# A change to a kernel

A Trainium2 kernel in raw Bass. Each change is traced through the code before it is run; then its result is given, and at the end why.

## The inputs

From the reference program:

~~~python
D_MODEL = 1024
BATCH = 1
SEQ = 512
DEPTH = 1
GRID_W = 64
CTX_LEN = 256
RET_HEADS = 4
RET_W = D_MODEL // 2
RET_HEAD_DIM = RET_W // RET_HEADS
MLSTM_HEADS = 4
MLSTM_W = D_MODEL // 2
MLSTM_HEAD_DIM = MLSTM_W // MLSTM_HEADS
MIX_W = RET_W + MLSTM_W
GATE_COLS = 4 * MLSTM_HEADS
IN_COLS = 4 * RET_W + 4 * MLSTM_W + GATE_COLS
CONV_W = 3
CHUNK = 128
ROPE_BASE = 10000.0
N_EXPERTS = 64
TOP_K = 8
N_GROUPS = 8
TOPK_GROUPS = 4
EXPERT_FF = 256
SHARED_FF = 256
ROUTED_SCALE = 2.5
EXPERT_BLOCK = 128
N_MOD = 6
EPS = 1e-6
kernel_name = 'hybrid_retention_mlstm_moe_dit_block'
_drawn_inputs = setup_inputs
def setup_inputs(seed: int = 0) -> dict:
    key = jax.random.key(seed)
    ks = jax.random.split(key, 24)
    f32 = jnp.float32
    def nrm(k, shape, scale):
        return jax.random.normal(k, shape, f32) * scale
    D = D_MODEL
    decay_base = jnp.asarray(np.log(-np.log(1.0 - 2.0 ** (-5.0 - np.arange(RET_HEADS)))), dtype=f32)
    fb = jnp.linspace(3.0, 6.0, MLSTM_HEADS, dtype=f32)
    zb = jnp.zeros((MLSTM_HEADS,), f32)
    gate_base = jnp.stack([zb, fb, zb, fb])
    return {
        'x': nrm(ks[0], (BATCH, SEQ, D), 1.0),
        'c': nrm(ks[1], (BATCH, D), 1.0),
        'ctx': nrm(ks[2], (BATCH, CTX_LEN, D), 1.0),
        'c_ctx': nrm(ks[3], (D,), 1.0),
        'w_mod': nrm(ks[4], (DEPTH, D, N_MOD * D), D ** -0.5),
        'b_mod': nrm(ks[5], (DEPTH, N_MOD * D), 0.02),
        'norm_g': 1.0 + nrm(ks[6], (DEPTH, 4, D), 0.05),
        'w_in': nrm(ks[7], (DEPTH, D, IN_COLS), D ** -0.5),
        'ret_log_decay': decay_base[None, None, :] + nrm(ks[8], (DEPTH, 2, RET_HEADS), 0.1),
        'ret_norm_g': 1.0 + nrm(ks[9], (DEPTH, RET_W), 0.05),
        'mlstm_conv_w': nrm(ks[10], (DEPTH, CONV_W, 2 * MLSTM_W), CONV_W ** -0.5),
        'mlstm_conv_b': nrm(ks[11], (DEPTH, 2 * MLSTM_W), 0.02),
        'mlstm_gate_b': gate_base[None] + nrm(ks[12], (DEPTH, 4, MLSTM_HEADS), 0.1),
        'mlstm_norm_g': 1.0 + nrm(ks[13], (DEPTH, MLSTM_W), 0.05),
        'w_out': nrm(ks[14], (DEPTH, MIX_W, D), MIX_W ** -0.5),
        'w_router': nrm(ks[15], (DEPTH, D, N_EXPERTS), D ** -0.5),
        'router_bias': nrm(ks[16], (DEPTH, N_EXPERTS), 0.01),
        'w_gate': nrm(ks[17], (DEPTH, N_EXPERTS, D, EXPERT_FF), D ** -0.5),
        'w_up': nrm(ks[18], (DEPTH, N_EXPERTS, D, EXPERT_FF), D ** -0.5),
        'w_down': nrm(ks[19], (DEPTH, N_EXPERTS, EXPERT_FF, D), EXPERT_FF ** -0.5),
        'ws_gate': nrm(ks[20], (DEPTH, D, SHARED_FF), D ** -0.5),
        'ws_up': nrm(ks[21], (DEPTH, D, SHARED_FF), D ** -0.5),
        'ws_down': nrm(ks[22], (DEPTH, SHARED_FF, D), SHARED_FF ** -0.5),
    }
def setup_inputs(seed=0):
    import zlib
    import numpy as np
    out = dict(_drawn_inputs(seed))
    spreads = {}
    factors = {'mlstm_conv_b': 6.794}
    for name, (base, spread) in spreads.items():
        noise = np.random.default_rng([zlib.crc32(name.encode()), seed]).standard_normal(out[name].shape)
        drawn = base * np.exp(spread * noise) if base else spread * noise
        out[name] = jnp.asarray(drawn.astype(out[name].dtype))
    for name, factor in factors.items():
        out[name] = (out[name] * factor).astype(out[name].dtype)
    return out
~~~

## The kernel

This version passes the check below. Parts that the changes do not touch are left out, as marked.

~~~python
from contextlib import ExitStack
import numpy as np
import concourse.bass as bass
from concourse import mybir
F32 = mybir.dt.float32
I32 = mybir.dt.int32
U32 = mybir.dt.uint32
ALU = mybir.AluOpType
ACT = mybir.ActivationFunctionType
AX = mybir.AxisListType
P = 128
D = 1024
KD = D // P
SEQ, CTX = 512, 256
# ... lines 15 to 18 left out
CHUNKS = TL + TC
GRID_W = 64
NE, TOPK, NG = 64, 8, 8
FF = 256
ROUTED_SCALE = 2.5
EPS = 1e-6
SCALE = HD ** -0.5
BIG = 1e30
# ... lines 27 to 33 stand in the diff
TRASH = SEQ
CONST = {}
_at = 0
for _name, _n in [("ident", P), ("iota", P), ("iota64", P), ("ones", P), ("le", P), ("lt", P), ("relp", P), ("reln", P),
                  ("negf", P), ("negb", P), ("ge", P), ("p", 1), ("rp", 1), ("p1", 1), ("rp1", 1),
                  ("trash", 1), ("half", 1), ("slot", 1), ("tok1", TL), ("eps", 1), ("sel", H * P), ("cos", TL * 64), ("sin", TL * 64)]:
    CONST[_name] = (_at, _at + _n)
    _at += _n
NCONST = _at
def constants():
# ... lines 44 to 69 left out
    sel = np.zeros((P, H, P), np.float32)
    for h in range(H):
        sel[h, h] = 1.0
# ... lines 73 to 106 left out
NSLOT = 3
NBANK = 6
def build(nc, t, out, upto=5):
    ctx = ExitStack()
    with ctx:
        def sb(name, shape, dt=F32):
            return ctx.enter_context(nc.sbuf_tensor(name, shape, dt))
        def sem(name):
            return ctx.enter_context(nc.semaphore(name))
        h_dram = nc.dram_tensor("h_rows", (SEQ, D), F32, kind="Internal").ap()
        y_dram = nc.dram_tensor("y_rows", (SEQ + P, D), F32, kind="Internal").ap()
        m_dram = nc.dram_tensor("mod_rows", (4, D), F32, kind="Internal").ap()
        CT = sb("CT", [P, NCONST])
        X = sb("X", [P, TL, D])
        RING = sb("RING", [P, U * 6144])
# ... lines 122 to 134 left out
        RARG = sb("RARG", [P, 3, 8])
        RDEC = sb("RDEC", [P, 3, 8])
        DPB = sb("DPB", [P, H, 12])
        GB = sb("GB", [4, 4])
        MST = sb("MST", [4, 2, 8])
# ... lines 140 to 145 stand in the diff
            a, b = CONST[name]
            return CT[0:rows, a:b]
        def ring(a, n, rows=P):
            return RING[0:rows, a:a + n]
        def pr(a, n, rows=P):
            return PR[0:rows, a:a + n]
        def heads(ap, m=HD):
            return ap.rearrange("p (t h d) -> p t h d", h=H, d=m)
        ident = const("ident")
# ... lines 155 to 161 stand in the diff
        RK = heads(pr(0, 2048))
        RV = heads(pr(2048, 2048))
        MQT = pr(4096, 2048).rearrange("p (h n) -> p h n", h=H)
        MKT = pr(6144, 2048).rearrange("p (h n) -> p h n", h=H)
# ... lines 166 to 188 left out
        ld_const, ld_vec, ld_x, ld_xc, ld_wg = (sem(n) for n in ("ld_const", "ld_vec", "ld_x", "ld_xc", "ld_wg"))
        slab_ld = [sem(f"slab_ld{s}") for s in range(NSLOT)]
        ps_full = sem("ps_full")
        ps_free = [sem(f"ps_free{b}") for b in range(NBANK)]
        cc_ok, ss_ok, std_ok, xn_ok, moda_ok, silu_ok, rope_own = (sem(n) for n in (
            "cc_ok", "ss_ok", "std_ok", "xn_ok", "moda_ok", "silu_ok", "rope_own"))
        ld_small, rarg_ok, rdec_ok, em_ok, em_used = (sem(n) for n in (
            "ld_small", "rarg_ok", "rdec_ok", "em_ok", "em_used"))
        ms_st = [sem(f"ms_st{i}") for i in range(2)]
        dve_own, act_own, pool_own = (sem(n) for n in ("dve_own", "act_own", "pool_own"))
        def own(eng, s, count, ins):
            count[0] += 1
            ins.then_inc(s, 1)
            eng.wait_ge(s, count[0])
        dve_n, act_n, pool_n = [0], [0], [0]
        def evacuated(eng, n):
            eng.wait_ge(ps_free[n % NBANK], n // NBANK + 1)
# ... lines 206 to 209 left out
        with nc.Block() as block:
            @block.sync
            def _(sp):
                for name, rows, at_row in (("c", 8, 0), ("c_ctx", 8, 8), ("norm0", 8, 16), ("bmod0", 16, 24),
# ... lines 214 to 217 left out
                    sp.dma_start(VEC[at_row:at_row + rows, :], src.rearrange("(r n) -> r n", n=P)).then_inc(ld_vec, 16)
                sp.dma_start(CT[:, :], t["consts"]).then_inc(ld_const, 16)
                for n in range(SLABS):
                    slot = n % NSLOT
                    if n == 0:
                        sp.wait_ge(ps_full, 1)
                    if n >= NSLOT:
                        sp.wait_ge(ps_full, last_of_slab[n - NSLOT] + 1)
# ... lines 226 to 238 left out
            def _(act):
# ... lines 240 to 264 left out
                for n, (what, _, i) in enumerate(jobs):
                    bank = n % NBANK
                    full = PS[:, bank, :]
# ... lines 268 to 316 left out
            def _(dve):
                def o(ins):
                    own(dve, dve_own, dve_n, ins)
# ... lines 320 to 344 left out
                for n, (what, _, i) in enumerate(jobs):
                    bank = n % NBANK
                    full = PS[:, bank, :]
# ... lines 348 to 393 left out
            def _(pe):
                pe.wait_ge(ld_const, 16)
                pe.wait_ge(ld_vec, 16 * 6)
                for n, (what, s, i) in enumerate(jobs):
                    bank = n % NBANK
                    full = PS[:, bank, :]
# ... lines 400 to 503 left out
        with nc.Block() as block:
# ... lines 505 to 556 left out
            def _(dve):
                def o(ins):
                    own(dve, dve_own, dve_n, ins)
# ... lines 560 to 567 left out
                def row(a, d, pos):
                    lo, hi = pos * P, (pos + 1) * P
# ... lines 570 to 589 left out
                for n in range(UNITS):
                    s, d = divmod(n, 2)
                    lo = pos_of(n) * P
# ... lines 593 to 678 left out
            def _(pe):
# ... lines 680 to 684 left out
                for n in range(UNITS):
                    lo = (n % 2) * (CHUNKS * P) + pos_of(n) * P
# ... lines 687 to 693 left out
                for n in range(UNITS):
# ... lines 695 to 698 left out
                    if lat:
# ... lines 700 to 706 left out
                        lo = pos_of(n) * P
# ... lines 708 to 768 left out
        ZERO = pr(16384, 1024)
# ... lines 770 to 774 left out
        def rt(a, n):
            return pr(20504 + a, n)
# ... lines 777 to 786 left out
        GMK = rt(1060, 8)
        GNEG = rt(1068, 8)
        T8 = rt(1076, 8)
        WS = rt(1084, 2)
        CNT = rt(1090, 4)
# ... lines 792 to 799 stand in the diff
            "gated", "bn", "sd", "yn", "yTf", "yTo", "zf", "zo", "sq", "x1", "sq2", "hp", "hst", "hst2", "hTf", "hTo"))
        r_full, sc_ok, sg_full, su_full, ss_silu, hid_ok, sT_full, sT_out, sd_full, sd_out, y_st, zero_ok = (sem("c_" + n) for n in (
            "rf", "sc", "sgf", "suf", "silu", "hid", "sTf", "sTo", "sdf", "sdo", "yst", "zero"))
        y_st2 = sem("c_yst2")
        sc_done = sem("sc_done")
        msk_ok, rank_full, cnt_full, cmp_in, cmp_ok, list_full, pend_full, bl_ok = (sem("c_" + n) for n in (
# ... lines 806 to 833 left out
        with nc.Block() as block:
            @block.sync
            def _(sp):
                sp.dma_start(GAIN[:, 0:W], t["ret_norm_g"][0].partition_broadcast(P)).then_inc(ld_gain, 16)
                sp.dma_start(GAIN[:, W:2 * W], t["mlstm_norm_g"][0].partition_broadcast(P)).then_inc(ld_gain, 16)
                sp.dma_start(WO, t["w_out"][0].rearrange("(k p) n -> p k n", p=P)).then_inc(ld_wo, 16)
                for m in range(4):
                    sp.dma_start(BC[:, m], m_dram[m].partition_broadcast(P)).then_inc(ld_bc, 16)
                for dst, src in zip(FOLD, [t["b_mod"][0, (2 + m) * D:(3 + m) * D] for m in range(4)] + [t["norm_g"][0, m] for m in (1, 2, 3)]):
                    sp.dma_start(dst, src.partition_broadcast(P)).then_inc(ld_fold, 16)
                sp.dma_start(WR, t["w_router"][0].rearrange("(p k) n -> p k n", k=KD)).then_inc(ld_wr, 16)
                sp.dma_start(RB, t["router_bias"][0].partition_broadcast(P)).then_inc(ld_rb, 16)
                sp.dma_start(SHG, t["ws_gate"][0].rearrange("(p k) n -> p k n", k=KD)).then_inc(ld_sh, 16)
                sp.dma_start(SHU, t["ws_up"][0].rearrange("(p k) n -> p k n", k=KD)).then_inc(ld_sh, 16)
                sp.dma_start(SHD, t["ws_down"][0].rearrange("(p c) n -> p c n", c=2)).then_inc(ld_sh, 16)
                for i in range(TL):
                    sp.wait_ge(hp_ok, i + 1)
                    sp.dma_start(h_dram[i * P:(i + 1) * P, :], HP[:, i % 2]).then_inc(h_st_s[i % 2], 16)
                for i in range(TL):
                    sp.wait_ge(sd_out, 2 * i + 2)
                    sp.dma_start(y_dram[i * P:(i + 1) * P, :], SHY[:, i % 2]).then_inc(y_st_s[i % 2], 16)
                for s in h_st_s + y_st_s:
                    sp.wait_ge(s, 16 * TL // 2)
            @block.gpsimd
            def _(pool):
                pool.wait_ge(ld_gain, 32)
                for i in range(TL):
# ... lines 861 to 868 stand in the diff
                    return nc.scalar.activation(dst, src_ss, ACT.Sqrt, bias=const("eps"), scale=1.0 / D)
                def mixed(i):
                    act.wait_ge(bn_ok, i + 1)
                    nc.scalar.activation(MVR[:, :, 1], MVR[:, :, 1], ACT.Sqrt, bias=const("eps")).then_inc(sd_ok, 1)
# ... lines 873 to 892 left out
                nc.scalar.activation(SC, PS[:, 6, 0:TL * NE].rearrange("p (t e) -> p t e", t=TL), ACT.Sigmoid).then_inc(sc_ok, 1)
                for i in range(TL):
# ... lines 895 to 897 left out
                    nc.scalar.activation(SHS[:, i % 2], PS[:, 0, 0:FF], ACT.Silu).then_inc(ss_silu, 1)
                    act.wait_ge(sT_full, i + 1)
                    nc.scalar.copy(SHT[:, i % 2], PS[:, 4, 0:FF].rearrange("p (c n) -> p c n", c=2)).then_inc(sT_out, 1)
# ... lines 901 to 906 left out
            def _(dve):
                def o(ins):
                    own(dve, dve_own, dve_n, ins)
# ... lines 910 to 930 left out
                def residual(i):
# ... lines 932 to 935 left out
                    nc.vector.tensor_tensor(X[:, i], X[:, i], TB, ALU.add).then_inc(x1_ok, 1)
# ... lines 937 to 942 left out
                    nc.vector.tensor_tensor(HP[:, i % 2].rearrange("q (k p) -> q p k", k=KD), TB.rearrange("q (p k) -> q p k", k=KD),
                                            BC[:, 1].rearrange("q (p k) -> q p k", k=KD), ALU.add).then_inc(hp_ok, 1)
# ... lines 945 to 962 left out
                nc.vector.memset(ZERO, 0.0).then_inc(zero_ok, 1)
# ... lines 964 to 967 left out
                for i in range(TL):
# ... lines 969 to 972 left out
                    nc.vector.tensor_tensor(SHH[:, i % 2].rearrange("p (c n) -> p n c", c=2), SHS[:, i % 2].rearrange("p (n c) -> p n c", c=2),
                                            PS[:, 1, 0:FF].rearrange("p (n c) -> p n c", c=2), ALU.mult).then_inc(hid_ok, 1)
# ... lines 975 to 978 left out
                o(nc.vector.scalar_tensor_tensor(out=rk1, in0=rank, scalar=1.0, in1=MSK, op0=ALU.add, op1=ALU.mult))
                for l in range(LEVELS):
                    nc.vector.tensor_scalar(RWL[:, :, l, 0:NE, 0], rk1, 1.0 + l * P, None, ALU.subtract)
                    last = nc.vector.tensor_copy(RWL[:, :, l, 0:NE, 1], WGT)
# ... lines 983 to 989 stand in the diff
                                                   op0=ALU.is_gt, op1=ALU.add).then_inc(cmp_in, 1)
                    dve.wait_ge(cmp_in, l)
                dve.wait_ge(pend_full, 1)
                o(nc.vector.tensor_copy(PEND[0:NE], PS[0:NE, 7, 1:2]))
                o(nc.vector.tensor_scalar(CMP[0:NE, :], const("iota", NE)[:, 0:LIST], PEND[0:NE], None, ALU.is_ge))
                o(nc.vector.tensor_tensor(PEND[0:NE], PEND[0:NE], CNT[0:NE, 0:1], ALU.subtract))
# ... lines 996 to 1003 stand in the diff
                o(nc.vector.tensor_scalar(level, level, float(LEVELS - 1), None, ALU.min))
# ... lines 1005 to 1016 stand in the diff
                    nc.vector.tensor_copy(RHS[:, u, :, 2], const("tok1"))
            @block.tensor
            def _(pe):
                def transpose_y(i):
# ... lines 1021 to 1048 left out
                def shared(i):
# ... lines 1050 to 1055 left out
                    for bank, w, done in ((0, SHG, sg_full), (1, SHU, su_full)):
                        for k in range(KD):
                            last = nc.tensor.matmul(PS[:, bank, 0:FF], HT2[:, k, i * P:(i + 1) * P], w[:, k, :], start=k == 0, stop=k == KD - 1)
                        last.then_inc(done, 1)
# ... lines 1060 to 1094 left out
                        last = nc.tensor.matmul(out_i, const("lt" if j == i else "ones"), MSK[:, j], start=j == 0, stop=j == i)
                last.then_inc(rank_full, 1)
                for i in range(TL):
                    last = nc.tensor.matmul(PS[0:NE, 7, 0:1], MSK[:, i], const("ones")[:, 0:1], start=i == 0, stop=i == TL - 1)
                last.then_inc(cnt_full, 1)
                pe.wait_ge(cmp_in, LEVELS - 1)
                nc.tensor.matmul(PS[0:NE, 7, 1:2], const("le", NE)[:, 0:NE], CNT[0:NE, 0:1], start=True, stop=True).then_inc(pend_full, 1)
# ... lines 1102 to 1111 stand in the diff
        XBT = pr(3072, 1024 * U).rearrange("p (u k n) -> p u k n", u=U, k=KD)
        YB = pr(6144, 1024 * U).rearrange("p (u n) -> p u n", u=U)
        OH = pr(9216, 512).rearrange("p (t n) -> p t n", t=TL)
        SG = pr(14336, FF * U).rearrange("p (u n) -> p u n", u=U)
        HB = pr(15104, FF * U).rearrange("p (u n) -> p u n", u=U)
        HBT = pr(15872, FF * U).rearrange("p (u n) -> p u n", u=U)
        EQ = pr(16640, U)
        EQ2 = pr(16644, U)
        WSLOT = RING.rearrange("p (s n) -> p s n", n=2048)
        weights = [("w_gate", 0, "e (p k) n -> e p (k n)", KD), ("w_up", 2048, "e (p k) n -> e p (k n)", KD),
# ... lines 1122 to 1128 stand in the diff
        x_ld = [sem(f"x_ld{u}") for u in range(U)]
        gu_full = sem("e_guf")
        gu_arrived, down_arrived = sem("gu_arrived"), sem("down_arrived")
        act_round, dve_round, pe_round = (sem(n + "_round") for n in ("act", "dve", "pe"))
        rhs_ok, oh_ok, idx_full, eq_ok, idx_ok, xT_full, xT_out = (sem("e_" + n) for n in (
# ... lines 1134 to 1142 stand in the diff
                def load(m, e, u):
                    dst, src = ring(u * 6144 + weights[m][1], 2048), w_src[m][bass.ds(e, 1)]
                    if m < 2:
                        src = src.rearrange("e p n -> (e p) n")
# ... lines 1147 to 1177 stand in the diff
                    small = pool.snap(entry(pool, SMALLS, j, 1))
                    pool.wait_ge(idx_ok, v)
                    pool.sem_inc(gather_go, 1)
                    with pool.If(small > 0):
                        nc.gpsimd.indirect_dma_start(
                            out=XB[0:SMALL, u], out_offset=None, in_=h_dram,
                            in_offset=bass.IndirectOffsetOnAxis(ap=IDX[0:SMALL, u, 0:1], axis=0)).then_inc(x_ld[u], 16)
                    with pool.Else():
# ... lines 1186 to 1203 stand in the diff
                                    out=y_half, out_offset=bass.IndirectOffsetOnAxis(ap=IDX[:, u, 2:3], axis=0),
                                    in_=YB[:, u, 0:512], in_offset=None, compute_op=ALU.add).then_inc(sc_done, 16)
                            with pool.Else():
                                nc.gpsimd.indirect_dma_start(
# ... lines 1208 to 1238 stand in the diff
            def _(dve):
                def one_hot(j, u, v):
                    code = entry(dve, CODE, j, CODES * LEVELS - 1)
                    nc.vector.tensor_copy(RHS[:, u, :, 0:2], RWLc[:, :, bass.ds(code, 1), :].rearrange("p t c w -> p t (c w)")).then_inc(rhs_ok, 1)
                    small = entry(dve, SMALLS, j, 1)
                    slots = CT[:, bass.ds(small * P + CONST["iota"][0], P)]
                    dve.wait_ge(rhs_ok, v)
                    for c in range(TL):
                        ins = nc.vector.tensor_scalar(OH[:, c], slots, RHS[:, u, c, 0:1], None, ALU.is_equal)
                    ins.then_inc(oh_ok, 1)
                def indices(u, v):
# ... lines 1250 to 1288 stand in the diff
                                dve.wait_ge(y_full, i * U + (u + 2))
                                nc.vector.tensor_copy(YB[:, u, 512:1024], PS[:, 7, :]).then_inc(y_dve, 1)
                        dve.sem_inc(dve_round, 1)
# ... lines 1292 to 1297 stand in the diff
                    last.then_inc(idx_full, 1)
                def transpose_x(u, arrived):
                    pe.wait_ge(x_ld[u], arrived)
                    for k in range(KD):
                        last = nc.tensor.transpose(PS[:, 2 + k // 4, (k % 4) * P:(k % 4 + 1) * P], XB[:, u, k * P:(k + 1) * P], ident)
                    last.then_inc(xT_full, 1)
                def gate_up_small(u, s):
                    for k in range(KD):
                        for c in range(2):
                            last = nc.tensor.matmul(PS[c * SMALL:(c + 1) * SMALL, 0, 0:FF], XBT[:, u, k, 0:SMALL],
                                                    WSLOT[:, 3 * s:3 * s + 2, k * FF + c * P:k * FF + (c + 1) * P], start=k == 0, stop=k == KD - 1)
                    last.then_inc(gu_full, 1)
                def down_small(u, s):
                    for c in range(2):
                        for half in range(2):
# ... lines 1313 to 1323 stand in the diff
                        for u in range(U):
# ... lines 1325 to 1372 stand in the diff
        if upto == 4:
            return
        YL = ring(0, TL * D).rearrange("p (t n) -> p t n", t=TL)
        TB2 = pr(0, 2 * D).rearrange("p (b n) -> p b n", b=2)
        RF = pr(2 * D, 2 * TL).rearrange("p (t n) -> p t n", n=2)
        yl_ld = [sem(f"yl_ld{i}") for i in range(TL)]
        fin_sq, fin_sd, fin_ok, out_st = (sem(n) for n in ("fin_sq", "fin_sd", "fin_ok", "out_st"))
        with nc.Block() as block:
            @block.sync
            def _(sp):
                for i in range(TL):
                    sp.dma_start(YL[:, i], y_dram[i * P:(i + 1) * P, :]).then_inc(yl_ld[i], 16)
                for i in range(TL):
                    sp.wait_ge(fin_ok, i + 1)
                    sp.dma_start(out[0, i * P:(i + 1) * P, :], X[:, i]).then_inc(out_st, 16)
                sp.wait_ge(out_st, 16 * TL)
            @block.scalar
            def _(act):
                for i in range(TL):
# ... lines 1392 to 1396 left out
                    nc.scalar.activation(RF[:, i, 1:2], RF[:, i, 0:1], ACT.Sqrt, bias=const("eps"), scale=1.0 / D).then_inc(fin_sd, 1)
            @block.vector
            def _(dve):
                for i in range(TL):
# ... lines 1401 to 1404 left out
                    nc.vector.tensor_tensor(X[:, i], X[:, i], TB2[:, i % 2], ALU.add).then_inc(fin_ok, 1)
# ... lines 1406 to 1423 left out
~~~

## The check

Each version is built for the chip and then run in the instruction-level simulator with its race detector on. The run must end, and the outputs must be finite and agree with the reference within bounds. A version can fail by a data race, a semaphore race, a deadlock, NaN or inf, wrong values, a read of memory that it has not written, or a refusal by the build. The simulator fills memory that was never written with NaN and refuses most reads of bytes that still belong to an earlier tile. The race detector takes semaphore waits and drains, with what follows from them, as order. Queue order serves between TensorE's matmuls and transposes, except in the row-tile case below; on another engine it does not order a compute instruction's write after an earlier compute instruction's read, whatever the distance. It also counts as data races, when nothing orders them, two engines on one PSUM bank and 32-partition quadrant, reads included; two matmuls from different row tiles of one tiling mode into one bank and quadrant; and two Pool instructions in which different Q7 cores both read or both write the same 16 partitions, the cores being counted from each operand's start partition. A wait on an engine's compute instruction covers its earlier compute instructions. Most reads of SBUF or PSUM bytes last written under another tensor's name are refused, padding included.

## Change 1, to the kernel above

~~~diff
--- before.py
+++ after.py
@@ -27,7 +27,7 @@
 U = 3
 MAX_BLOCKS = NE + SEQ * TOPK // P - 1
 ITERS = -(-MAX_BLOCKS // U)
-LIST = U * ITERS + 2
+LIST = U * ITERS + 3
 CODES = NE + 1
 LEVELS = SEQ // P
 SMALL = P // 2
@@ -140,6 +140,7 @@
         DEN = sb("DEN", [P, 8])
         IDX = sb("IDX", [P, U, 3], U32)
         WCOL = sb("WCOL", [P, U, 1])
+        TOK = sb("TOK", [P, U, 1])
         RHS = sb("RHS", [P, U, TL, 3])
         PS = ctx.enter_context(nc.psum_tensor("PS", [P, 8, 512], F32))
         def const(name, rows=P):
@@ -155,7 +156,7 @@
         cos = const("cos").rearrange("p (t d) -> p t d", t=TL)
         sin = const("sin").rearrange("p (t d) -> p t d", t=TL)
         sel = const("sel").rearrange("p (h m) -> p h m", h=H)
-        BLI = CT[0:1, CONST["sel"][0]:CONST["sel"][0] + 4 * LIST + NE + 1].bitcast(I32)
+        BLI = CT[0:1, CONST["sel"][0]:CONST["sel"][0] + 4 * LIST + NE + 2].bitcast(I32)
         slab = [ring(s * 4096, 4096).rearrange("p (k n) -> p k n", k=KD) for s in range(NSLOT)]
         HT = ring(12288, 4096).rearrange("p (k n) -> p k n", k=KD)
         HTC = ring(16384, 2048).rearrange("p (k n) -> p k n", k=KD)
@@ -792,8 +793,8 @@
         PEND = rt(1096, 1)
         CMP = rt(1100, LIST)
         CMP2 = rt(1200, LIST)
-        BIGE = rt(1300, 1)
-        JST = rt(1302, 4 * LIST + 1 + NE)
+        NTOK = rt(1300, 1)
+        JST = rt(1302, 4 * LIST + 2 + NE)
         BLF = pr(19456, 6 * LIST, 1).rearrange("p (a n) -> p a n", a=6)
         ld_wo, ld_wr, ld_sh, ld_bc, ld_fold, ld_gain, ld_rb = (sem("ld_" + n) for n in ("wo", "wr", "sh", "bc", "fold", "gain", "rb"))
         gated, bn_ok, sd_ok, yn_ok, yT_full, yT_out, z_full, z_out, sq_ok, x1_ok, sq2_ok, hp_ok, h_st, h_st2, hT_full, hT_out = (sem("c_" + n) for n in (
@@ -861,8 +862,9 @@
                     nc.gpsimd.tensor_tensor(RG[:, i], RG[:, i], GAIN[:, 0:W], ALU.mult)
                     nc.gpsimd.tensor_tensor(MO[:, i], MO[:, i], GAIN[:, W:2 * W], ALU.mult).then_inc(gated, 1)
                 pool.wait_ge(zero_ok, 1)
-                pool.dma_start(y_dram[TRASH:TRASH + P, :], ZERO).then_inc(sc_done, 16)
-                pool.wait_ge(sc_done, 16)
+                for lo in (0, SMALL):
+                    pool.dma_start(y_dram[TRASH + lo:TRASH + lo + SMALL, :], ZERO[lo:lo + SMALL]).then_inc(sc_done, 16)
+                pool.wait_ge(sc_done, 32)
             @block.scalar
             def _(act):
                 def norm_std(i, dst, src_ss):
@@ -983,7 +985,7 @@
                 o(last)
                 dve.wait_ge(cnt_full, 1)
                 cnt = PS[0:NE, 7, 0:1]
-                nc.vector.tensor_scalar(BIGE[0:NE], cnt, float(SMALL), None, ALU.is_gt)
+                nc.vector.tensor_copy(NTOK[0:NE], cnt)
                 o(nc.vector.tensor_scalar(CNT[0:NE, 0:1], cnt, 0.0, None, ALU.is_gt))
                 for l in range(1, LEVELS):
                     nc.vector.scalar_tensor_tensor(out=CNT[0:NE, 0:1], in0=cnt, scalar=float(l * P), in1=CNT[0:NE, 0:1],
@@ -996,8 +998,8 @@
                 nc.vector.scalar_tensor_tensor(out=CMP2[0:NE, :], in0=const("iota", NE)[:, 0:LIST], scalar=PEND[0:NE], in1=CMP[0:NE, :],
                                                op0=ALU.is_ge, op1=ALU.subtract).then_inc(cmp_ok, 1)
                 dve.wait_ge(list_full, 1)
-                o(nc.vector.tensor_copy(JST[0:1, :], PS[0:1, 7, 2:3 + 4 * LIST + NE]))
-                e_j, st_j, big_j, slot_j = (JST[0:1, m * LIST:(m + 1) * LIST] for m in range(4))
+                o(nc.vector.tensor_copy(JST[0:1, :], PS[0:1, 7, 2:4 + 4 * LIST + NE]))
+                e_j, st_j, n_j, slot_j = (JST[0:1, m * LIST:(m + 1) * LIST] for m in range(4))
                 total = JST[0:1, 4 * LIST:4 * LIST + 1]
                 code, expert, small, slot, level, full = (BLF[:, m, :] for m in range(6))
                 o(nc.vector.tensor_tensor(level, const("iota", 1)[:, 0:LIST], st_j, ALU.subtract))
@@ -1005,12 +1007,13 @@
                 nc.vector.scalar_tensor_tensor(out=code, in0=level, scalar=float(CODES), in1=e_j, op0=ALU.mult, op1=ALU.add)
                 nc.vector.tensor_scalar(expert, e_j, float(NE - 1), None, ALU.min)
                 nc.vector.tensor_copy(slot, slot_j)
-                o(nc.vector.tensor_scalar(small, big_j, -1.0, 1.0, ALU.mult, ALU.add))
+                o(nc.vector.scalar_tensor_tensor(out=full, in0=level, scalar=float(-P), in1=n_j, op0=ALU.mult, op1=ALU.add))
+                o(nc.vector.tensor_scalar(small, full, float(SMALL), None, ALU.is_le))
                 o(nc.vector.tensor_copy(BLI[:, 0:4 * LIST], BLF[:, 0:4, :].rearrange("p a n -> p (a n)")))
-                nc.vector.tensor_scalar(BLI[:, 4 * LIST:4 * LIST + NE], JST[0:1, 4 * LIST + 1:], 1.0, None, ALU.add)
+                nc.vector.tensor_scalar(BLI[:, 4 * LIST:4 * LIST + NE + 1], JST[0:1, 4 * LIST + 1:], 1.0, None, ALU.add)
                 o(nc.vector.tensor_scalar(full[:, 0:ITERS], const("iota", 1)[:, 0:ITERS], float(U), total, ALU.mult, ALU.is_lt))
                 o(nc.vector.reduce_sum(full[:, ITERS:ITERS + 1], full[:, 0:ITERS], AX.X))
-                nc.vector.tensor_copy(BLI[:, 4 * LIST + NE:], full[:, ITERS:ITERS + 1]).then_inc(bl_ok, 1)
+                nc.vector.tensor_copy(BLI[:, 4 * LIST + NE + 1:], full[:, ITERS:ITERS + 1]).then_inc(bl_ok, 1)
                 dve.wait_ge(bl_ok, 1)
                 nc.vector.memset(pr(0, 1024 * U), 0.0)
                 for u in range(U):
@@ -1102,10 +1105,10 @@
                 pe.wait_ge(cmp_ok, 1)
                 nc.tensor.matmul(PS[0:1, 7, 2:2 + LIST], const("ones", NE)[:, 0:1], CMP[0:NE, :], start=True, stop=True)
                 nc.tensor.matmul(PS[0:1, 7, 2 + LIST:2 + 2 * LIST], CNT[0:NE, 0:1], CMP[0:NE, :], start=True, stop=True)
-                nc.tensor.matmul(PS[0:1, 7, 2 + 2 * LIST:2 + 3 * LIST], BIGE[0:NE, 0:1], CMP2[0:NE, :], start=True, stop=True)
+                nc.tensor.matmul(PS[0:1, 7, 2 + 2 * LIST:2 + 3 * LIST], NTOK[0:NE, 0:1], CMP2[0:NE, :], start=True, stop=True)
                 nc.tensor.matmul(PS[0:1, 7, 2 + 3 * LIST:2 + 4 * LIST], const("slot", NE), CMP2[0:NE, :], start=True, stop=True)
                 nc.tensor.matmul(PS[0:1, 7, 2 + 4 * LIST:3 + 4 * LIST], CNT[0:NE, 0:1], const("ones", NE)[:, 0:1], start=True, stop=True)
-                nc.tensor.matmul(PS[0:1, 7, 3 + 4 * LIST:3 + 4 * LIST + NE], CNT[0:NE, 0:1], const("le", NE)[:, 0:NE], start=True, stop=True).then_inc(list_full, 1)
+                nc.tensor.matmul(PS[0:1, 7, 3 + 4 * LIST:4 + 4 * LIST + NE], CNT[0:NE, 0:1], const("lt", NE)[:, 0:NE + 1], start=True, stop=True).then_inc(list_full, 1)
         if upto == 3:
             return
         XB = pr(0, 1024 * U).rearrange("p (u n) -> p u n", u=U)
@@ -1122,7 +1125,7 @@
                    ("w_down", 4096, "e (k p) n -> e p k n", 2)]
         w_src = [t[name][0].rearrange(how, k=k) for name, _, how, k in weights]
         y_half = y_dram.rearrange("r (s n) -> (r s) n", s=2)
-        CODE, EXPERT, SMALLS, SLOT, PEND1 = (m * LIST for m in range(5))
+        CODE, EXPERT, SMALLS, SLOT, BEFORE1 = (m * LIST for m in range(5))
         def entry(eng, what, j, hi):
             return eng.value_load(BLI[0:1, bass.ds(j + what, 1)], min_val=0, max_val=hi)
         w_ld = [[sem(f"{name}_ld{u}") for u in range(U)] for name, *_ in weights]
@@ -1134,9 +1137,10 @@
             "rhs", "oh", "idxf", "eq", "idx", "xTf", "xTo"))
         silu2_ok, hid2_ok, h2T_full, h2T_out, y_full, y_act, y_dve = (sem("e_" + n) for n in (
             "silu", "hid", "hTf", "hTo", "yf", "yact", "ydve"))
+        sidx_ok = sem("e_sidx")
         gather_go, scatter_go = sem("gather_go"), sem("scatter_go")
         def rounds(eng):
-            return eng.snap(eng.value_load(BLI[0:1, 4 * LIST + NE:4 * LIST + NE + 1], min_val=1, max_val=ITERS))
+            return eng.snap(eng.value_load(BLI[0:1, 4 * LIST + NE + 1:4 * LIST + NE + 2], min_val=1, max_val=ITERS))
         with nc.Block() as block:
             @block.sync
             def _(sp):
@@ -1147,31 +1151,38 @@
                     else:
                         dst, src = dst.rearrange("p (k n) -> p k n", k=2), src.rearrange("e p k n -> (e p) k n")
                     sp.dma_start(dst, src).then_inc(w_ld[m][u], 16)
-                def arrived(u, count):
+                def gu_complete(u, count):
                     for m in range(2):
                         sp.wait_ge(w_ld[m][u], count)
                     sp.sem_inc(gu_arrived, 1)
+                def down_complete(u, count):
                     sp.wait_ge(w_ld[2][u], count)
                     sp.sem_inc(down_arrived, 1)
-                def reload(e, u, last_count):
-                    done = sp.snap(sp.value_load(BLI[0:1, bass.ds(e + (PEND1 - U), 1)], min_val=1, max_val=MAX_BLOCKS + 1))
-                    sp.wait_ge(gu_full, done)
+                def blocks_before(e):
+                    return sp.snap(sp.value_load(BLI[0:1, bass.ds(e + BEFORE1, 1)], min_val=1, max_val=MAX_BLOCKS + 1))
+                def step(e, u, count):
+                    gu_done, down_done = blocks_before(e - 2), blocks_before(e - 3)
+                    sp.wait_ge(gu_full, gu_done)
                     for m in range(2):
                         load(m, e, u)
-                    sp.wait_ge(y_full, done)
-                    load(2, e, u)
-                    arrived((u - 1) % U, last_count)
+                    sp.wait_ge(y_full, down_done)
+                    load(2, e - 1, (u - 1) % U)
+                    gu_complete((u - 1) % U, count)
+                    down_complete((u - 2) % U, count if u != 1 else count - 16 if isinstance(count, int) else count + (-16))
                 for u in range(U):
-                    for m in range(3):
+                    for m in range(3 if u < U - 1 else 2):
                         load(m, u, u)
                 for u in range(U - 1):
-                    arrived(u, 16)
+                    gu_complete(u, 16)
+                down_complete(0, 16)
                 with sp.Fori(1, NE // U) as i:
                     for u in range(U):
-                        reload(i * U + u, u, i * 16 + (16 if u else 0))
-                for e in range(NE - NE % U, NE):
-                    reload(e, e % U, 16 * ((e - 1) // U + 1))
-                arrived((NE - 1) % U, 16 * ((NE - 1) // U + 1))
+                        step(i * U + u, u, i * 16 + (16 if u else 0))
+                step(NE - 1, 0, 16 * ((NE - 2) // U + 1))
+                load(2, NE - 1, 0)
+                gu_complete(0, 16 * ((NE - 1) // U + 1))
+                down_complete(2, 16 * ((NE - 2) // U + 1))
+                down_complete(0, 16 * ((NE - 1) // U + 1))
             @block.gpsimd
             def _(pool):
                 def gather(j, u, v):
@@ -1186,18 +1197,19 @@
                         nc.gpsimd.indirect_dma_start(
                             out=XB[:, u], out_offset=None, in_=h_dram,
                             in_offset=bass.IndirectOffsetOnAxis(ap=IDX[:, u, 0:1], axis=0)).then_inc(x_ld[u], 16)
-                gather(0, 0, 1)
-                gather(1, 1, 2)
+                for u in range(U):
+                    gather(u, u, u + 1)
                 n_rounds = rounds(pool)
                 with pool.Fori(0, ITERS) as i:
                     with pool.If(i < n_rounds):
                         for u in range(U):
                             pool.wait_ge(xT_full, i * U + (u + 1))
-                            gather(i * U + (u + 2), (u + 2) % U, i * U + (u + 3))
+                            gather(i * U + (u + 3), u, i * U + (u + 4))
                             small = pool.snap(entry(pool, SMALLS, i * U + u, 1))
-                            pool.wait_ge(y_act, i * U + (u + 1))
+                            pool.wait_ge(y_act, i * U + (u + 2))
                             pool.wait_ge(y_dve, i * U + (u + 1))
-                            pool.wait_ge(sc_done, i * (16 * U) + 16 * (u + 1))
+                            pool.wait_ge(sidx_ok, i * U + (u + 1))
+                            pool.wait_ge(sc_done, i * (16 * U) + 16 * (u + 2))
                             pool.sem_inc(scatter_go, 1)
                             with pool.If(small > 0):
                                 nc.gpsimd.indirect_dma_start(
@@ -1208,31 +1220,38 @@
                                     out=y_dram, out_offset=bass.IndirectOffsetOnAxis(ap=IDX[:, u, 1:2], axis=0),
                                     in_=YB[:, u], in_offset=None, compute_op=ALU.add).then_inc(sc_done, 16)
                         pool.sem_inc(scatter_go, 1)
-                pool.wait_ge(sc_done, n_rounds * (16 * U) + 16)
-                pool.wait_ge(x_ld[1], n_rounds * 16 + 16)
+                pool.wait_ge(sc_done, n_rounds * (16 * U) + 32)
+                pool.wait_ge(x_ld[U - 1], n_rounds * 16 + 16)
             @block.scalar
             def _(act):
+                def silu(j, u, v):
+                    small = act.snap(entry(act, SMALLS, j, 1))
+                    act.wait_ge(gu_full, v + 1)
+                    with act.If(small > 0):
+                        nc.scalar.activation(SG[:, u, 0:P], PS[:, 0, 0:P], ACT.Silu).then_inc(silu2_ok, 1)
+                    with act.Else():
+                        nc.scalar.activation(SG[:, u], PS[:, 0, 0:FF], ACT.Silu).then_inc(silu2_ok, 1)
                 def xT_evacuate(u, v):
                     act.wait_ge(xT_full, v)
                     for half in range(2):
                         ins = nc.scalar.copy(XBT[:, u, half * 4:half * 4 + 4, :], PS[:, 2 + half, :].rearrange("p (k n) -> p k n", k=4))
                     ins.then_inc(xT_out, 1)
+                act.sem_inc(y_act, 1)
                 xT_evacuate(0, 1)
+                silu(0, 0, 1)
+                xT_evacuate(1, 2)
                 n_rounds = rounds(act)
                 with act.Fori(0, ITERS) as i:
                     with act.If(i < n_rounds):
                         for u in range(U):
+                            silu(i * U + (u + 1), (u + 1) % U, i * U + (u + 2))
+                            xT_evacuate((u + 2) % U, i * U + (u + 3))
                             small = act.snap(entry(act, SMALLS, i * U + u, 1))
-                            act.wait_ge(gu_full, i * U + (u + 2))
+                            act.wait_ge(sc_done, i * (16 * U) + 16 * (u + 1))
+                            act.wait_ge(y_full, i * U + (u + 2))
                             with act.If(small > 0):
-                                nc.scalar.activation(SG[:, u, 0:P], PS[:, 0, 0:P], ACT.Silu).then_inc(silu2_ok, 1)
-                                xT_evacuate((u + 1) % U, i * U + (u + 2))
-                                act.wait_ge(y_full, i * U + (u + 2))
                                 nc.scalar.copy(YB[:, u, 0:512], PS[:, 6, :]).then_inc(y_act, 1)
                             with act.Else():
-                                nc.scalar.activation(SG[:, u], PS[:, 0, 0:FF], ACT.Silu).then_inc(silu2_ok, 1)
-                                xT_evacuate((u + 1) % U, i * U + (u + 2))
-                                act.wait_ge(y_full, i * U + (u + 2))
                                 nc.scalar.copy(YB[:, u, 0:512], PS[:, 6, :]).then_inc(y_act, 1)
                         act.sem_inc(act_round, 1)
             @block.vector
@@ -1250,39 +1269,45 @@
                     dve.wait_ge(idx_full, v)
                     nc.vector.tensor_scalar(IDX[:, u, 0:1], PS[:, 5, 1:2], 1.0, 0.0, ALU.subtract, ALU.max)
                     nc.vector.tensor_copy(WCOL[:, u], PS[:, 5, 0:1])
-                    nc.vector.tensor_scalar(EQ[:, u:u + 1], PS[:, 5, 1:2], 0.0, const("trash"), ALU.is_equal, ALU.mult).then_inc(eq_ok, 1)
-                    dve.wait_ge(eq_ok, 2 * v - 1 if isinstance(v, int) else v + v - 1)
+                    nc.vector.tensor_copy(TOK[:, u], PS[:, 5, 1:2]).then_inc(idx_ok, 1)
+                def scatter_index(u, v):
+                    dve.wait_ge(idx_ok, v)
+                    nc.vector.tensor_scalar(EQ[:, u:u + 1], TOK[:, u], 0.0, const("trash"), ALU.is_equal, ALU.mult).then_inc(eq_ok, 1)
+                    dve.wait_ge(eq_ok, v + v + (-1))
                     nc.vector.tensor_scalar(EQ2[:, u:u + 1], EQ[:, u:u + 1], 2.0, const("half"), ALU.mult, ALU.add).then_inc(eq_ok, 1)
-                    nc.vector.tensor_scalar(IDX[:, u, 1:2], PS[:, 5, 1:2], 1.0, EQ[:, u:u + 1], ALU.subtract, ALU.add)
+                    nc.vector.tensor_scalar(IDX[:, u, 1:2], TOK[:, u], 1.0, EQ[:, u:u + 1], ALU.subtract, ALU.add)
                     dve.wait_ge(eq_ok, v + v)
-                    nc.vector.tensor_scalar(IDX[:, u, 2:3], PS[:, 5, 1:2], 2.0, EQ2[:, u:u + 1], ALU.mult, ALU.add).then_inc(idx_ok, 1)
-                one_hot(0, 0, 1)
-                indices(0, 1)
-                one_hot(1, 1, 2)
-                indices(1, 2)
+                    nc.vector.tensor_scalar(IDX[:, u, 2:3], TOK[:, u], 2.0, EQ2[:, u:u + 1], ALU.mult, ALU.add).then_inc(sidx_ok, 1)
+                def hidden(j, u, v):
+                    small = dve.snap(entry(dve, SMALLS, j, 1))
+                    with dve.If(small > 0):
+                        dve.wait_ge(silu2_ok, v)
+                        nc.vector.scalar_tensor_tensor(out=HB[:, u, 0:P], in0=SG[:, u, 0:P], scalar=WCOL[:, u], in1=PS[:, 0, P:2 * P],
+                                                       op0=ALU.mult, op1=ALU.mult).then_inc(hid2_ok, 1)
+                    with dve.Else():
+                        dve.wait_ge(silu2_ok, v)
+                        nc.vector.scalar_tensor_tensor(out=HB[:, u], in0=SG[:, u], scalar=WCOL[:, u], in1=PS[:, 0, FF:2 * FF],
+                                                       op0=ALU.mult, op1=ALU.mult).then_inc(hid2_ok, 1)
+                for u in range(U):
+                    one_hot(u, u, u + 1)
+                    indices(u, u + 1)
+                hidden(0, 0, 1)
                 n_rounds = rounds(dve)
                 with dve.Fori(0, ITERS) as i:
                     with dve.If(i < n_rounds):
                         for u in range(U):
-                            ahead = (u + 2) % U
-                            one_hot(i * U + (u + 2), ahead, i * U + (u + 3))
                             small = dve.snap(entry(dve, SMALLS, i * U + u, 1))
+                            dve.wait_ge(sc_done, i * (16 * U) + 16 * (u + 1))
+                            scatter_index(u, i * U + (u + 1))
+                            one_hot(i * U + (u + 3), u, i * U + (u + 4))
                             with dve.If(small > 0):
-                                dve.wait_ge(gu_full, i * U + (u + 2))
-                                dve.wait_ge(silu2_ok, i * U + (u + 1))
-                                nc.vector.scalar_tensor_tensor(out=HB[:, u, 0:P], in0=SG[:, u, 0:P], scalar=WCOL[:, u], in1=PS[:, 0, P:2 * P],
-                                                               op0=ALU.mult, op1=ALU.mult).then_inc(hid2_ok, 1)
                                 dve.wait_ge(h2T_full, i * U + (u + 1))
                                 nc.vector.tensor_copy(HBT[:, u, 0:P], PS[:, 4, 0:P]).then_inc(h2T_out, 1)
                             with dve.Else():
-                                dve.wait_ge(gu_full, i * U + (u + 2))
-                                dve.wait_ge(silu2_ok, i * U + (u + 1))
-                                nc.vector.scalar_tensor_tensor(out=HB[:, u], in0=SG[:, u], scalar=WCOL[:, u], in1=PS[:, 0, FF:2 * FF],
-                                                               op0=ALU.mult, op1=ALU.mult).then_inc(hid2_ok, 1)
                                 dve.wait_ge(h2T_full, i * U + (u + 1))
                                 nc.vector.tensor_copy(HBT[:, u], PS[:, 4, 0:FF]).then_inc(h2T_out, 1)
-                            dve.wait_ge(sc_done, i * (16 * U) + 16 * (u + 1))
-                            indices(ahead, i * U + (u + 3))
+                            hidden(i * U + (u + 1), (u + 1) % U, i * U + (u + 2))
+                            indices(u, i * U + (u + 4))
                             with dve.If(small > 0):
                                 dve.sem_inc(y_dve, 1)
                             with dve.Else():
@@ -1292,6 +1317,8 @@
             @block.tensor
             def _(pe):
                 def slots(u, v):
+                    if not isinstance(v, int) or v > 1:
+                        pe.wait_ge(idx_ok, v + (-1))
                     pe.wait_ge(oh_ok, v)
                     for c in range(TL):
                         last = nc.tensor.matmul(PS[:, 5, 0:2], OH[:, c], RHS[:, u, c, 1:3], start=c == 0, stop=c == TL - 1)
@@ -1313,11 +1340,35 @@
                             last = nc.tensor.matmul(PS[half * SMALL:(half + 1) * SMALL, 6, :], HBT[:, u, c * SMALL:(c + 1) * SMALL],
                                                     WSLOT[:, 3 * s + 2, c * 1024 + half * 512:c * 1024 + (half + 1) * 512], start=c == 0, stop=c == 1)
                     last.then_inc(y_full, 1)
+                def by_slot(slot, products, u):
+                    with pe.If(slot < 1):
+                        products(u, 0)
+                    with pe.Else():
+                        with pe.If(slot < 4):
+                            products(u, 1)
+                        with pe.Else():
+                            products(u, 2)
+                def gate_up(j, u, v):
+                    small = pe.snap(entry(pe, SMALLS, j, 1))
+                    slot = pe.snap(entry(pe, SLOT, j, 3 * (U - 1)))
+                    expert = pe.snap(entry(pe, EXPERT, j, NE - 1))
+                    pe.wait_ge(gu_arrived, expert + 1)
+                    with pe.If(small > 0):
+                        pe.wait_ge(xT_out, v)
+                        by_slot(slot, gate_up_small, u)
+                    with pe.Else():
+                        pe.wait_ge(xT_out, v)
+                        for k in range(KD):
+                            last = nc.tensor.matmul(PS[:, 0, :], XBT[:, u, k, :], WSLOT[:, bass.ds(slot, 2), k * FF:(k + 1) * FF],
+                                                    start=k == 0, stop=k == KD - 1)
+                        last.then_inc(gu_full, 1)
                 pe.sem_inc(gu_full, 1)
                 pe.sem_inc(y_full, 1)
-                slots(0, 1)
-                slots(1, 2)
+                for u in range(U):
+                    slots(u, u + 1)
                 transpose_x(0, 16)
+                gate_up(0, 0, 1)
+                transpose_x(1, 16)
                 n_rounds = rounds(pe)
                 with pe.Fori(0, ITERS) as i:
                     with pe.If(i < n_rounds):
@@ -1325,48 +1376,27 @@
                             small = pe.snap(entry(pe, SMALLS, i * U + u, 1))
                             slot = pe.snap(entry(pe, SLOT, i * U + u, 3 * (U - 1)))
                             expert = pe.snap(entry(pe, EXPERT, i * U + u, NE - 1))
-                            pe.wait_ge(gu_arrived, expert + 1)
+                            pe.wait_ge(hid2_ok, i * U + (u + 1))
+                            gate_up(i * U + (u + 1), (u + 1) % U, i * U + (u + 2))
                             with pe.If(small > 0):
-                                pe.wait_ge(xT_out, i * U + (u + 1))
-                                with pe.If(slot < 1):
-                                    gate_up_small(u, 0)
-                                with pe.Else():
-                                    with pe.If(slot < 4):
-                                        gate_up_small(u, 1)
-                                    with pe.Else():
-                                        gate_up_small(u, 2)
-                                transpose_x((u + 1) % U, i * 16 + (32 if u == U - 1 else 16))
-                                pe.wait_ge(idx_ok, i * U + (u + 2))
-                                slots((u + 2) % U, i * U + (u + 3))
-                                pe.wait_ge(hid2_ok, i * U + (u + 1))
                                 nc.tensor.transpose(PS[:, 4, 0:P], HB[:, u, 0:P], ident).then_inc(h2T_full, 1)
-                                pe.wait_ge(h2T_out, i * U + (u + 1))
-                                pe.wait_ge(down_arrived, expert + 1)
-                                with pe.If(slot < 1):
-                                    down_small(u, 0)
-                                with pe.Else():
-                                    with pe.If(slot < 4):
-                                        down_small(u, 1)
-                                    with pe.Else():
-                                        down_small(u, 2)
                             with pe.Else():
-                                pe.wait_ge(xT_out, i * U + (u + 1))
-                                for k in range(KD):
-                                    last = nc.tensor.matmul(PS[:, 0, :], XBT[:, u, k, :], WSLOT[:, bass.ds(slot, 2), k * FF:(k + 1) * FF],
-                                                            start=k == 0, stop=k == KD - 1)
-                                last.then_inc(gu_full, 1)
-                                transpose_x((u + 1) % U, i * 16 + (32 if u == U - 1 else 16))
-                                pe.wait_ge(hid2_ok, i * U + (u + 1))
                                 for c in range(2):
                                     last = nc.tensor.transpose(PS[:, 4, c * P:(c + 1) * P], HB[:, u, c * P:(c + 1) * P], ident)
                                 last.then_inc(h2T_full, 1)
-                                pe.wait_ge(idx_ok, i * U + (u + 2))
-                                slots((u + 2) % U, i * U + (u + 3))
+                            transpose_x((u + 2) % U, i * 16 + (32 if u else 16))
+                            slots(u, i * U + (u + 4))
+                            pe.wait_ge(down_arrived, expert + 1)
+                            pe.wait_ge(y_act, i * U + (u + 1))
+                            with pe.If(small > 0):
                                 pe.wait_ge(h2T_out, i * U + (u + 1))
-                                pe.wait_ge(down_arrived, expert + 1)
+                                by_slot(slot, down_small, u)
+                            with pe.Else():
+                                pe.wait_ge(h2T_out, i * U + (u + 1))
                                 for half in range(2):
                                     for c in range(2):
-                                        last = nc.tensor.matmul(PS[:, 6 + half, :], HBT[:, u, c * P:(c + 1) * P], WSLOT[:, bass.ds(slot + 2, 1), c * 1024 + half * 512:c * 1024 + (half + 1) * 512],
+                                        last = nc.tensor.matmul(PS[:, 6 + half, :], HBT[:, u, c * P:(c + 1) * P],
+                                                                WSLOT[:, bass.ds(slot + 2, 1), c * 1024 + half * 512:c * 1024 + (half + 1) * 512],
                                                                 start=c == 0, stop=c == 1)
                                 last.then_inc(y_full, 1)
                         pe.sem_inc(pe_round, 1)
~~~

### Trace

**Step 1. Hunks in order.**
- `LIST` grows to `U*ITERS+3`; a new SBUF `TOK` appears; `BLI` gets one more word beyond the `LIST` growth.
- `BIGE` becomes `NTOK`; `JST` grows by one word beyond the `LIST` growth.
- The trash rows are zeroed by two DMAs, with `sc_done` based at 32.
- `small` is derived per block from `n_j`; `PEND1` becomes `BEFORE1` (matrix `lt`, 65 columns, bank 7).
- sync: `step` splits gate/up and down waits and loads the down weights one expert later.
- Pool: three gathers ahead; `sidx_ok`; shifted `y_act` and `sc_done` counts.
- ACT: `silu(j+1)` and `xT_evacuate(j+2)` precede the YB copy of block j.
- DVE: `scatter_index`, `hidden` one block ahead, `indices` three ahead.
- PE: `gate_up(j+1)` before the h transpose of j; `slots(j+3)`; the down product of j last.

**Step 2. Sizes.** `MAX_BLOCKS` = 95, `ITERS` = 32, `LIST` = 99. `CMP` ends at 1199 and `CMP2` at 1299, before 1300. `JST` has 396+2+64 = 462 words, equal to PS columns 2 to 464, inside the bank's 512. `BLI` has 462 words in `sel`'s 512. `BLF` ends at 19456+594 = 20050, below 20504. The furthest list entry read is 3·31+2+3 = 98, the last one. The length of PR is left out.

**Step 3. List contents.** With `lt`, column e sums the blocks of experts below e, then 1 is added; 65 columns give e = 0..64. The round count sits at 4·LIST+65, where `rounds` reads it. `full` = n − 128·level is written under `o(...)`, read under `o(...)`, then rewritten. `NTOK` is written before the `o` on `CNT`, so `cmp_ok` covers it. Past-end entries have n = 0, slot 0 and expert 63, which are consistent values.

**Step 4. sc_done.** Two initial DMAs give 32, waited in full before the block ends. Pool waits 16(j+2) = 32+16j, so every earlier scatter has finished and only one is in flight. ACT and DVE wait 16(j+1), that is, scatters through j−2. Block j−3 used the same YB and IDX slot, so that suffices.

**Step 5. DVE buffers.** Does `indices(j+3)` overwrite `TOK[:, u]` under the last read in `scatter_index(j)`? Between them `one_hot` waits `rhs_ok` on a later DVE instruction, which covers that read. `WCOL[:, u]` was read by `hidden(j)`; the `h2T_full` wait follows PE's wait on `hid2_ok`. `IDX` column 0 differs in bytes from columns 1 and 2, which scatter j reads. Gather j's index read ended before PE's `x_ld` wait for j. `eq_ok` goes 1, 2, 3, 4, matching 2v−1 and 2v. `OH` is rewritten only after `idx_full` for its last matmuls.

**Step 6. PSUM.**
- Bank 0: `gate_up(j+1)` follows `hid2_ok` ≥ j+1, and `hidden(j)` itself follows `silu2_ok`.
- Banks 2 and 3: `transpose_x(j+2)` follows `gate_up(j+1)`'s wait `xT_out` ≥ j+2.
- Bank 4: PE waited `h2T_out` for j−1 before the previous down product.
- Bank 5: `slots` waits `idx_ok` ≥ v−1, and the increment is on the last bank 5 read.
- Bank 6: `y_act` starts at 1, so j+1 covers the copy of j−1. Bank 7: the `h2T_out` wait covers DVE's earlier copy of j−1.

**Step 7. XB, XBT and gathers.** Gather j+3 waits `xT_full` ≥ j+1. For `transpose_x((u+2)%U)`, u=0 waits 16i+16 on slot 2, and u=1 waits 16i+32 on slot 0: the right counts. XBT for j+2 is written after `xT_full` ≥ j+3, issued behind `gate_up(j−1)`. At the end, PE waits slots 0 and 1, and Pool waits slot 2.

**Step 8. Hang at start or in the middle?** Block 0: slots, gather, transpose, `gate_up(0)` needs `gu_arrived` 1, which sync gives before `step(3)`. For a first block j+1 of expert e, `gu_arrived` e+1 comes in `step(e+1)`, which needs gate/up through `before(e-1)` and down products through `before(e-2)`. PE has finished down products through j−1, which is before(e)−1 of them. That is enough unless both preceding experts are empty; with a mean of 64 tokens per expert that is not expected. Pool's gather j+3 needs `indices(j+3)`, which PE's `slots` permits before down product j. No cycle shows.

**Step 9. sync counts.** Loop e = 3..62. At i=1: u=0 signals gate/up of expert 2 at 16 and down of expert 1 at 16. u=1 signals gate/up of 3 at 32, down of 2 at 32−16 = 16. u=2 gives down of 3 at 32. All correct. At `step(63, 0, 336)`: expert 62 has 21 loads and expert 61 has 21, 336 each.

**Step 10. sync overwrites.** `load(m, e, u)` for gate/up replaces expert e−3 and waits `gu_full` ≥ before(e−2)+1: right. `load(2, e - 1, ...)` replaces expert e−4's down weights and waits `y_full` ≥ before(e−3)+1: right. For e=63 this loads expert 62 over 59 after `y_full` ≥ before(60)+1.

**Step 11. The tail.** `step(NE - 1, 0, ...)` is followed at once by `load(2, NE - 1, 0)`. That DMA writes `ring(4096, 2048)`, the down weights of slot 0, held until then by expert 60. What orders it after expert 60's down matmuls? Those end at `y_full` = before(61)+1. The largest `y_full` wait so far is before(60)+1. Could `gu_full` ≥ before(61)+1 serve? It shows that `gate_up` of expert 60's last block J is complete, but PE issues `gate_up(J)` during iteration J−1, ahead of down(J−1) and down(J). The remaining waits, `gu_complete(2, 336)` and `down_complete(1, 336)`, concern only `w_ld`, DMAs into other slots. So down(J) reads `WSLOT` row 2 unordered with the DMA write. The Trainium skill's DMA page says that waits sit on the issuing sequencer, and here that sequencer has none for this read.

**Step 12. Is the pair certain?** Expert 60 must own at least one block, which a mean of 64 tokens makes practically sure. The missing edge is independent of timing, so the detector meets it on any schedule. Later `down_complete(0, 352)` signals only the new data and does not protect the old.

**Step 13. Weighing.** Sizes, PSUM banks, index buffers and counts close. The one fault is the final down load, which lacks a `y_full` wait of before(61)+1. Wrong values could follow as well, but the unordered pair should be reported first. The forecast is a data race on RING between sync's DMA and PE.

Verdict before the run: it fails with a data race (chance of passing: 6 in 100).

### Result

The version failed with a data race.

~~~text
RaceCondition: Single-core race (core 0)
READ(RING) without proper synchronization with prior op WRITE(RING) that updates w_down_ld0 to 352, but this READ only waited on w_down_ld0 >= 336. The prior op is SDMA packets on HWDGE queue of SP (qSPDynamicHW) engines 0,1,2,3,4,5,6,7,8,9,10,11,12,13,14,15 (#246 on engine 0).
Prior Instruction I-3623 :  SP DMACopy out=[dt.float32@RING_set+4096:[[18432, 128], [1024, 2], [1, 1024]]] in=[dt.float32@in_w_down_set+16515072:[[1024, 128], [131072, 2], [1, 1024]]] queue=qSPDynamicHW mode=Copy oob_is_err=True cce_op=AluOpType.bypass single_packet=False ant_dge_precooked=True  update:S[w_down_ld0]+=16
Current Instruction I-5692 :  PE Matmult out=[dt.float32@PS_set+3072:[[4096, 64], [1, 512]]] in=[dt.float32@RING_set+4096:[[18432, 128], [1, 512]], dt.float32@PR_set+16384:[[24600, 128], [1, 64]]] start_tensor_calc=True stop_tensor_calc=False tile_size=(128, 64) tile_position=(0, 0) 
~~~

## Trying a fix

Step 11 found this fault. The unwaited write I-3623 at RING+4096 is `load(2, NE - 1, 0)`, raising `w_down_ld0` to 352; PE's read I-5692 waited only for expert 60's 336. The load needs `y_full` at before(61)+1.

~~~diff
--- before.py
+++ after.py
@@ -1180,7 +1180,8 @@
                         step(i * U + u, u, i * 16 + (16 if u else 0))
                 step(NE - 1, 0, 16 * ((NE - 2) // U + 1))
-                load(2, NE - 1, 0)
                 gu_complete(0, 16 * ((NE - 1) // U + 1))
                 down_complete(2, 16 * ((NE - 2) // U + 1))
+                sp.wait_ge(y_full, blocks_before(NE - 3))
+                load(2, NE - 1, 0)
                 down_complete(0, 16 * ((NE - 1) // U + 1))
             @block.gpsimd
~~~

`blocks_before(NE - 3)` is before(61)+1, so every down product through expert 60 ends before slot 0 is overwritten. Signalling experts 63 and 62 first lets PE's early `gate_up` reach any later expert, so the new wait closes no cycle. `down_arrived` still rises in expert order, and 352 is still awaited. One more value load on sync and a fault that the race hid are the remaining risks. Chance of passing: 88 in 100.

The patched version passed the check.

The run confirms that step 11's missing wait was what failed: with `blocks_before(NE - 3)` the check passes, though the patched version was not run on a chip. The patch cures the fault with exactly the count needed. The moved signals, which no run tested alone, put expert 63's down load after three more arrival waits. The wait could stand directly before the load in the old order, but would hang if experts 61 and 62 were both empty. Step 8's case remains in the patched version: the first block of an expert up to 62 still hangs if the two experts just before it are empty and an earlier one is not. These inputs did not meet it.

## Why change 1 failed

The deciding rule comes from the code and the message: an overwrite of bytes that another engine reads needs a wait that covers its last reader, here a down product: a wait on that reader or on something ordered after it. A wait on an earlier stage of the same block is not enough. In the old kernel `reload` waited on `y_full` with its own `done` before `load(2, e, u)`, the last expert included.

A chip could be harmed: the DMA page puts semaphore waits on the issuing sequencer, and that sequencer had none for this read, so expert 60 could use expert 63's weights.

The trace in hindsight. The verdict before the run was right, and step 11 decided it; its reading that `gu_full` cannot serve holds. Step 3 took the contents of `lt` from its name, as the lines of `constants()` are left out. Steps 8 and 12 rested on a mean of 64 tokens per expert; the reported read shows that expert 60 had a block. The patched version, which differs by the wait and by the order of the last signals, passed, which supports steps 2 to 10 for these inputs in the simulator, including the absence of a hang there.

To carry over. When a prefetch loop is shifted so that one load is peeled off after its last step, check that a wait ahead of the peeled load still covers the last reader of the slot. When products are software-pipelined, check that the count waited for implies that this reader has finished, and not only an earlier stage of the same block.
